# Ordering of the stage 2 value-row stores on the sync queue against the Pool engine's zeroing of the sampling buffers

A Trainium2 kernel in raw Bass, reviewed for correctness before it was run.

## The reference

~~~python
import jax
import jax.numpy as jnp
from jax import lax
import numpy as np
D_MODEL = 1024
BATCH = 1
SEQ = 512
DEPTH = 1
DEC_BATCH = 8
DEC_SEQ = 4
PAST_LEN = 2048
PAGE_SIZE = 128
HEAD_DIM = 64
ATTN_WIDTH = D_MODEL // 2
N_HEADS = ATTN_WIDTH // HEAD_DIM
CONV_WIDTH = D_MODEL - ATTN_WIDTH
CONV_K = 3
MIX_WIDTH = ATTN_WIDTH + CONV_WIDTH
IN_COLS = 3 * ATTN_WIDTH + 3 * CONV_WIDTH
BRANCHES = ((128, 1), (512, 4), (2048, 16))
W_MAX = 2048
Q_BLOCK = 128
ROPE_THETA = 10000.0
N_EXPERTS = 64
TOP_K = 8
N_GROUPS = 8
TOPK_GROUPS = 4
D_EXPERT = D_MODEL // 4
D_SHARED = D_EXPERT
ROUTED_SCALE = 2.5
MOE_BLOCK = 128
EPS = 1e-6
kernel_name = 'hymba_dilated_conv_moe_step'
def rms_norm(x, gain=None):
    xf = x.astype(jnp.float32)
    y = xf * lax.rsqrt(jnp.mean(xf * xf, axis=-1, keepdims=True) + EPS)
    if gain is not None:
        y = y * gain.astype(jnp.float32)
    return y.astype(x.dtype)
def rotary(x, pos):
    half = HEAD_DIM // 2
    inv_freq = ROPE_THETA ** (-jnp.arange(half, dtype=jnp.float32) / half)
    ang = pos.astype(jnp.float32)[:, None] * inv_freq[None, :]
    cos = jnp.cos(ang)[None, :, None, :]
    sin = jnp.sin(ang)[None, :, None, :]
    xf = x.astype(jnp.float32)
    x1, x2 = xf[..., :half], xf[..., half:]
    return jnp.concatenate([x1 * cos - x2 * sin, x2 * cos + x1 * sin], axis=-1).astype(x.dtype)
def _dilated_attention_seq(q, k_ext, v_ext, pos0):
    t = q.shape[0]
    qb = Q_BLOCK if t % Q_BLOCK == 0 else t
    n_blocks = t // qb
    scale = HEAD_DIM ** -0.5
    offsets = [jnp.arange(qb)[:, None] - d * jnp.arange(w // d + 1)[None, :] for (w, d) in BRANCHES]
    def one_block(blk):
        start = blk * qb
        q_blk = lax.dynamic_slice_in_dim(q, start, qb, axis=0)
        outs, lses = [], []
        for off in offsets:
            rows = W_MAX + start + off
            k_g = k_ext[rows]
            v_g = v_ext[rows]
            s = jnp.einsum('qhd,qjhd->hqj', q_blk, k_g, preferred_element_type=jnp.float32) * scale
            s = jnp.where((pos0 + rows >= 0)[None], s, -jnp.inf)
            m = jnp.max(s, axis=-1, keepdims=True)
            p = jnp.exp(s - m)
            den = jnp.sum(p, axis=-1)
            o = jnp.einsum('hqj,qjhd->qhd', p, v_g.astype(jnp.float32)) / jnp.transpose(den)[..., None]
            outs.append(o)
            lses.append(m[..., 0] + jnp.log(den))
        alpha = jax.nn.softmax(jnp.stack(lses), axis=0)
        alpha = jnp.transpose(alpha, (0, 2, 1))[..., None]
        out = alpha[0] * outs[0]
        for i in range(1, len(outs)):
            out = out + alpha[i] * outs[i]
        return out.astype(q.dtype)
    out = lax.map(one_block, jnp.arange(n_blocks))
    return out.reshape(t, N_HEADS, HEAD_DIM)
def dilated_attention(q, k_ext, v_ext, pos0):
    return lax.map(lambda a: _dilated_attention_seq(a[0], a[1], a[2], pos0), (q, k_ext, v_ext))
def moe_ffn(h, w_router, router_bias, w_exp_gate, w_exp_up, w_exp_down, w_sh_gate, w_sh_up, w_sh_down):
    n, d = h.shape
    scores = jax.nn.sigmoid(jnp.einsum('nd,de->ne', h, w_router, preferred_element_type=jnp.float32))
    sel = scores + router_bias.astype(jnp.float32)
    grp = jnp.sum(lax.top_k(sel.reshape(n, N_GROUPS, N_EXPERTS // N_GROUPS), 2)[0], axis=-1)
    _, gidx = lax.top_k(grp, TOPK_GROUPS)
    gmask = jnp.any(gidx[:, :, None] == jnp.arange(N_GROUPS)[None, None, :], axis=1)
    sel = jnp.where(jnp.repeat(gmask, N_EXPERTS // N_GROUPS, axis=1), sel, -jnp.inf)
    _, eidx = lax.top_k(sel, TOP_K)
    gate = jnp.take_along_axis(scores, eidx, axis=1)
    gate = gate / jnp.sum(gate, axis=-1, keepdims=True) * ROUTED_SCALE
    a = n * TOP_K
    e_flat = eidx.reshape(a)
    t_flat = jnp.repeat(jnp.arange(n, dtype=jnp.int32), TOP_K)
    g_flat = gate.reshape(a)
    order = jnp.argsort(e_flat)
    e_s, t_s, g_s = e_flat[order], t_flat[order], g_flat[order]
    sizes = jnp.bincount(e_flat, length=N_EXPERTS)
    padded = (sizes + MOE_BLOCK - 1) // MOE_BLOCK * MOE_BLOCK
    pad_end = jnp.cumsum(padded)
    pad_start = pad_end - padded
    grp_start = jnp.cumsum(sizes) - sizes
    dest = pad_start[e_s] + jnp.arange(a) - grp_start[e_s]
    n_blk = -(-(a + N_EXPERTS * (MOE_BLOCK - 1)) // MOE_BLOCK)
    m_rows = n_blk * MOE_BLOCK
    tok = jnp.zeros((m_rows,), jnp.int32).at[dest].set(t_s)
    gw = jnp.zeros((m_rows,), jnp.float32).at[dest].set(g_s)
    blk_e = jnp.minimum(jnp.searchsorted(pad_end, jnp.arange(n_blk) * MOE_BLOCK, side='right'), N_EXPERTS - 1)
    def expert_block(args):
        tb, gb, e = args
        xb = h[tb]
        hid = jax.nn.silu(xb @ w_exp_gate[e]) * (xb @ w_exp_up[e])
        return (hid @ w_exp_down[e]) * gb[:, None].astype(h.dtype)
    outs = lax.map(expert_block, (tok.reshape(n_blk, MOE_BLOCK), gw.reshape(n_blk, MOE_BLOCK), blk_e))
    routed = jnp.zeros_like(h).at[tok].add(outs.reshape(m_rows, d))
    shared = (jax.nn.silu(h @ w_sh_gate) * (h @ w_sh_up)) @ w_sh_down
    return routed + shared
def hybrid_layer(x, c, k_past, v_past, conv_past, start_pos, w_ada, b_ada, w_in, conv_w,
                 g_attn_out, g_conv_out, w_out, w_router, router_bias, w_exp_gate, w_exp_up,
                 w_exp_down, w_sh_gate, w_sh_up, w_sh_down):
    b, t, d = x.shape
    mod = (jax.nn.silu(c) @ w_ada + b_ada).reshape(b, 6, d)
    sh1, sc1, g1 = mod[:, 0, None, :], mod[:, 1, None, :], mod[:, 2, None, :]
    sh2, sc2, g2 = mod[:, 3, None, :], mod[:, 4, None, :], mod[:, 5, None, :]
    hmix = rms_norm(x) * (1.0 + sc1) + sh1
    proj = hmix @ w_in
    cuts = np.cumsum([ATTN_WIDTH] * 3 + [CONV_WIDTH] * 2).tolist()
    q, k, v, hc, gb, gc = jnp.split(proj, cuts, axis=-1)
    pos = start_pos + jnp.arange(t)
    q = rotary(q.reshape(b, t, N_HEADS, HEAD_DIM), pos)
    k = rotary(k.reshape(b, t, N_HEADS, HEAD_DIM), pos)
    v = v.reshape(b, t, N_HEADS, HEAD_DIM)
    pad = jnp.zeros((b, W_MAX - k_past.shape[1], N_HEADS, HEAD_DIM), x.dtype)
    k_ext = jnp.concatenate([pad, k_past.astype(x.dtype), k], axis=1)
    v_ext = jnp.concatenate([pad, v_past.astype(x.dtype), v], axis=1)
    attn = dilated_attention(q, k_ext, v_ext, start_pos - W_MAX).reshape(b, t, ATTN_WIDTH)
    u = gc * hc
    u_ext = jnp.concatenate([conv_past.astype(x.dtype), u], axis=1)
    conv = u_ext[:, 0:t] * conv_w[0]
    for i in range(1, CONV_K):
        conv = conv + u_ext[:, i:i + t] * conv_w[i]
    yconv = gb * conv
    mix = jnp.concatenate([rms_norm(attn, g_attn_out), rms_norm(yconv, g_conv_out)], axis=-1) @ w_out
    x = x + g1 * mix
    hff = rms_norm(x) * (1.0 + sc2) + sh2
    ff = moe_ffn(hff.reshape(b * t, d), w_router, router_bias, w_exp_gate, w_exp_up, w_exp_down,
                 w_sh_gate, w_sh_up, w_sh_down).reshape(b, t, d)
    x = x + g2 * ff
    return x, k, v, u_ext[:, -(CONV_K - 1):]
def setup_inputs(seed: int = 0) -> dict:
    key = jax.random.key(seed)
    ks = jax.random.split(key, 24)
    def nrm(k, shape, scale):
        return jax.random.normal(k, shape, jnp.float32) * scale
    d = D_MODEL
    buf = min(W_MAX, PAST_LEN)
    return {
        'x_prompt': nrm(ks[0], (BATCH, SEQ, d), 1.0),
        'x_sample': nrm(ks[1], (DEC_BATCH, DEC_SEQ, d), 1.0),
        'c_prompt': nrm(ks[2], (BATCH, d), 1.0),
        'c_sample': nrm(ks[3], (DEC_BATCH, d), 1.0),
        'cache_k': nrm(ks[4], (DEPTH, DEC_BATCH, buf, N_HEADS, HEAD_DIM), 1.0),
        'cache_v': nrm(ks[5], (DEPTH, DEC_BATCH, buf, N_HEADS, HEAD_DIM), 1.0),
        'state_conv': nrm(ks[6], (DEPTH, DEC_BATCH, CONV_K - 1, CONV_WIDTH), 1.0),
        'w_ada': nrm(ks[7], (DEPTH, d, 6 * d), 0.5 * d ** -0.5),
        'b_ada': nrm(ks[8], (DEPTH, 6 * d), 0.02),
        'w_in': nrm(ks[9], (DEPTH, d, IN_COLS), d ** -0.5),
        'conv_w': nrm(ks[10], (DEPTH, CONV_K, CONV_WIDTH), CONV_K ** -0.5),
        'g_attn_out': 1.0 + nrm(ks[11], (DEPTH, ATTN_WIDTH), 0.02),
        'g_conv_out': 1.0 + nrm(ks[12], (DEPTH, CONV_WIDTH), 0.02),
        'w_out': nrm(ks[13], (DEPTH, MIX_WIDTH, d), MIX_WIDTH ** -0.5),
        'w_router': nrm(ks[14], (DEPTH, d, N_EXPERTS), d ** -0.5),
        'router_bias': nrm(ks[15], (DEPTH, N_EXPERTS), 0.01),
        'w_exp_gate': nrm(ks[16], (DEPTH, N_EXPERTS, d, D_EXPERT), d ** -0.5),
        'w_exp_up': nrm(ks[17], (DEPTH, N_EXPERTS, d, D_EXPERT), d ** -0.5),
        'w_exp_down': nrm(ks[18], (DEPTH, N_EXPERTS, D_EXPERT, d), D_EXPERT ** -0.5),
        'w_sh_gate': nrm(ks[19], (DEPTH, d, D_SHARED), d ** -0.5),
        'w_sh_up': nrm(ks[20], (DEPTH, d, D_SHARED), d ** -0.5),
        'w_sh_down': nrm(ks[21], (DEPTH, D_SHARED, d), D_SHARED ** -0.5),
        'g_final': 1.0 + nrm(ks[22], (d,), 0.02),
    }
def reference(x_prompt, x_sample, c_prompt, c_sample, cache_k, cache_v, state_conv, w_ada, b_ada,
              w_in, conv_w, g_attn_out, g_conv_out, w_out, w_router, router_bias, w_exp_gate,
              w_exp_up, w_exp_down, w_sh_gate, w_sh_up, w_sh_down, g_final):
    bp, s, _ = x_prompt.shape
    bs = x_sample.shape[0]
    keep_p = min(W_MAX, s)
    xp, xs = x_prompt, x_sample
    kp_l, vp_l, cp_l, ks_l, vs_l, cs_l = [], [], [], [], [], []
    for l in range(DEPTH):
        empty_kv = jnp.zeros((bp, 0, N_HEADS, HEAD_DIM), x_prompt.dtype)
        zero_conv = jnp.zeros((bp, CONV_K - 1, CONV_WIDTH), x_prompt.dtype)
        xp, kp, vp, cp = hybrid_layer(
            xp, c_prompt, empty_kv, empty_kv, zero_conv, 0,
            w_ada[l], b_ada[l], w_in[l], conv_w[l], g_attn_out[l], g_conv_out[l], w_out[l],
            w_router[l], router_bias[l], w_exp_gate[l], w_exp_up[l], w_exp_down[l],
            w_sh_gate[l], w_sh_up[l], w_sh_down[l])
        xs, ksn, vsn, csn = hybrid_layer(
            xs, c_sample, cache_k[l], cache_v[l], state_conv[l], PAST_LEN,
            w_ada[l], b_ada[l], w_in[l], conv_w[l], g_attn_out[l], g_conv_out[l], w_out[l],
            w_router[l], router_bias[l], w_exp_gate[l], w_exp_up[l], w_exp_down[l],
            w_sh_gate[l], w_sh_up[l], w_sh_down[l])
        kp_l.append(kp[:, s - keep_p:])
        vp_l.append(vp[:, s - keep_p:])
        cp_l.append(cp)
        ks_l.append(ksn)
        vs_l.append(vsn)
        cs_l.append(csn)
    y_prompt = rms_norm(xp, g_final)
    y_sample = rms_norm(xs, g_final)
    return (y_prompt, y_sample, jnp.stack(kp_l), jnp.stack(vp_l), jnp.stack(cp_l),
            jnp.stack(ks_l), jnp.stack(vs_l), jnp.stack(cs_l))
_drawn_inputs = setup_inputs
def setup_inputs(seed=0):
    import zlib
    import numpy as np
    out = dict(_drawn_inputs(seed))
    spreads = {}
    factors = {'g_attn_out': 3.823, 'g_conv_out': 4.006, 'g_final': 2.812}
    for name, (base, spread) in spreads.items():
        noise = np.random.default_rng([zlib.crc32(name.encode()), seed]).standard_normal(out[name].shape)
        drawn = base * np.exp(spread * noise) if base else spread * noise
        out[name] = jnp.asarray(drawn.astype(out[name].dtype))
    for name, factor in factors.items():
        out[name] = (out[name] * factor).astype(out[name].dtype)
    return out
~~~

## The kernel before

This version failed with a semaphore race:

~~~text
SemaphoreRace: SP (I-988) increments semaphore 100:stored from 64 to 80 and is not ordered after Pool (I-1023)'s wait for it >= 64, which can be met by SP (I-88) (incremented it to 16), SP (I-89) (incremented it to 32), SP (I-92) (incremented it to 48), SP (I-93) (incremented it to 64) and also by SP (I-89) (incremented it to 32), SP (I-92) (incremented it to 48), SP (I-93) (incremented it to 64) and this update: on hardware the wait may pass after either.
~~~

Parts that the change does not touch are left out, as marked.

~~~python
import numpy as np
from contextlib import ExitStack
import concourse.bass as bass
from concourse import mybir
F32 = mybir.dt.float32
BF16 = mybir.dt.bfloat16
I32 = mybir.dt.int32
U32 = mybir.dt.uint32
ALU = mybir.AluOpType
ACT = mybir.ActivationFunctionType
AX = mybir.AxisListType
P = 128
D = 1024
KC = D // P
SEQ, DEC_B, DEC_T = 512, 8, 4
NS = DEC_B * DEC_T
NTOK = SEQ + NS
NPT = SEQ // P
NT = NPT + 1
HEADS, HD = 8, 64
W = HEADS * HD
WC = W // P
PAST, WIN = 2048, 512
WIN0 = PAST - WIN
SPARSE = WIN0 // 16
SK = WIN + 4 * SPARSE + NS
NE, TOPK, NGRP, GSZ = 64, 8, 8, 8
FE = 256
EPS = 1e-6
NADA, NIN = 12, 6
LANE = 64
LANES = P // LANE
QUEUES = 2 * LANES
MAXB = (NTOK * TOPK + NE * (LANE - 1)) // LANE
TRIPS = -(-MAXB // QUEUES)
TAB = QUEUES * TRIPS + 6 * LANES
OUTSIDE = 8192
BRANCHES = ((128, 1), (512, 4), (2048, 16))
C_ID, C_IOTA, C_ROUND, C_TRI, C_ONE = 0, 128, 256, 384, 512
C_LOW, C_VALID, C_MOD, C_DIV, C_TRIP, C_CQ, C_LP = 640, 704, 709, 710, 712, 746, 750
C_POW = C_LP + NT * 5
C_FOLD = C_POW + 1
C_AT = C_FOLD + NS
C_END = C_AT + LANES
A_PM, A_PN = 0, 512
A_SM = 1024
A_SN = A_SM + 2 * SK
A_BD = A_SN + 2 * SK
A_SEL = A_BD + W
A_END = A_SEL + 2 * NS
# ... lines 51 to 110 left out
def layer(nc, io):
    ctx = ExitStack()
    def sem(name):
        return ctx.enter_context(nc.semaphore(name))
    def keep(name, shape, dt=F32):
        return ctx.enter_context(nc.sbuf_tensor("sb_" + name, shape, dt))
    psum = ctx.enter_context(nc.psum_tensor("psum", [P, 8, 512], F32))
    mod_rows = nc.dram_tensor("mod_rows", (1 + DEC_B, 6 * D), F32, kind="Internal").ap()
    h_rows = nc.dram_tensor("h_rows", (NTOK, D), F32, kind="Internal").ap()
    sums = [nc.dram_tensor(f"sum{j}", (NTOK, D), F32, kind="Internal").ap() for j in range(LANES)]
# ... lines 121 to 141 left out
    def stage_1():
        st = ExitStack()
        def tmp(name, shape, dt=F32):
            return st.enter_context(nc.sbuf_tensor("sb_" + name, shape, dt))
# ... lines 146 to 181 left out
        TURN_C, TURN_STATE, TURN_MOD, TURN_TAIL = 1, 2, 3, 4
# ... lines 183 to 457 left out
                    for t in range(NPT):
                        n = j * NPT + t
                        v.wait_ge(proj, n + 1)
                        rotate(dst, psum[:, n % 3, :], t)
                        v.sem_inc(qk_ok, 1)
                        if t == 1:
                            v.wait_ge(merged, 4 + j)
                            rotate(dst, psum[0:NS, 6, :], NPT)
                            v.sem_inc(merge_read, 1)
            @block.tensor
            def _(pe):
                pe.wait_ge(cst_in, 16)
                pe.wait_ge(c_in, 32)
                for k in range(KC):
                    last = pe.transpose(psum[:, 0, 9 * k:9 * k + 9], c_sb[:, k * P:(k + 1) * P], ident[0:9, 0:9])
                last.then_inc(turned, 1)
                pe.wait_ge(cT_ok, 1)
                def modulation(slabs):
                    for n in slabs:
                        s, u = n // 4, n % 4
                        pe.wait_ge(slab_in[n % 3], 16 * (n // 3 + 1))
                        for k in (2 * u, 2 * u + 1):
                            for j in range(4):
                                last = pe.matmul(psum[32 * j:32 * (j + 1), ada_bank[s], :], cT[:, k, :],
                                                 slab[:, n % 3, k % 2, j * W:(j + 1) * W], start=(k == 0), stop=(k == KC - 1))
                        last.then_inc(slab_used, 1)
                def sample_strips(j):
                    if j:
                        pe.wait_ge(part_ok, j)
                    else:
                        pe.wait_ge(hT_v, NT + KC // 2 + 1)
                    for i in range(2):
                        for a in range(4):
                            k = 2 * a + i
                            last = pe.matmul(psum[32 * a:32 * (a + 1), 5, :], hT[:, k, SEQ:], ring[:, j % 3, k, :],
                                             start=(i == 0), stop=(i == 1))
                    last.then_inc(part_ps, 1)
                fold = cst[:, C_FOLD:C_FOLD + NS]
                def merge_turned(j):
                    pe.wait_ge(part_ok, j + 1)
                    if j:
                        pe.wait_ge(merge_read, j)
                    for c in range(WC):
                        last = pe.matmul(psum[:, 6, c * NS:(c + 1) * NS], part[:, c * P:(c + 1) * P], fold, start=True, stop=True)
                    last.then_inc(merged, 1)
                def merge_rows(j):
                    pe.wait_ge(part_ok, j + 1)
                    pe.wait_ge(merge_read, j)
                    pe.matmul(psum[0:NS, 6, :], fold, part[:, :], start=True, stop=True).then_inc(merged, 1)
                def conv_block(j):
                    pe.wait_ge(w_in[j % 3], 16 * (j // 3 + 1))
                    for m in range(WC):
                        i = j * WC + m
                        if i >= 2:
                            if i - 2 < WC:
                                pe.wait_ge(hc_ok, i - 1)
                            else:
                                pe.wait_ge(gcb_ok, i - 1 - WC)
                        for k in range(KC):
                            if i == 0:
                                pe.wait_ge((hT_v, hT_a)[k % 2], NT + k // 2 + 1)
                            last = pe.matmul(psum[:, 3 + i % 2, :], ring[:, j % 3, k, m * P:(m + 1) * P], hT[:, k, 0:SEQ],
                                             start=(k == 0), stop=(k == KC - 1))
                        last.then_inc(cmm, 1)
                        if m == 0:
                            sample_strips(j)
                        if m == 1:
                            merge_turned(j)
                modulation((0, 1))
                for t in range(NT):
                    r = rows(t)
                    pe.wait_ge(h_ok, t + 1)
                    for half in range(2):
                        i = 2 * t + half
                        if i >= 4:
                            pe.wait_ge((hT_a, hT_v)[half], t - 1)
                        for k in range(4):
                            kk = 4 * half + k
                            last = pe.transpose(psum[:, 3 + i % 4, k * P:k * P + r], xh[0:r, t, kk * P:(kk + 1) * P],
                                                ident[0:r, 0:r])
                        last.then_inc(hT_ps, 1)
                modulation((2, 3))
                pe.wait_ge(small_in, 7 * 16)
                for m in range(WC):
                    last = pe.transpose(psum[:, 7, 16 * m:16 * m + 16], state[:, m * P:(m + 1) * P], ident[0:16, 0:16])
                last.then_inc(turned, 1)
                pe.wait_ge(mod_ok, 1)
                for c in range(4):
                    last = pe.transpose(psum[:, 0, c * P:(c + 1) * P], mod[:, 0, c * P:(c + 1) * P], ident)
                last.then_inc(turned, 1)
                conv_block(0)
                modulation((4, 5, 6))
                conv_block(1)
                modulation((7,))
                pe.wait_ge(st_ok, 1)
                modulation((8, 9))
                conv_block(2)
                modulation((10, 11))
                pe.wait_ge(mod_ok, 2)
                pe.wait_ge(mt_ok, 1)
                for j in range(3):
                    n = 3 + j
                    pe.wait_ge(w_in[n % 3], 16 * (n // 3 + 1))
                    if j == 1:
                        pe.wait_ge(tail_ok, 1)
                        pe.wait_ge(gcb_ok, 2 * WC)
                        for m in range(WC):
                            last = pe.transpose(psum[0:18, 3, m * P:(m + 1) * P], tail[:, m, :], ident)
                        last.then_inc(turned, 1)
                        pe.wait_ge(sq_ok, 2 * WC)
                        pe.wait_ge(mod_ok, 3)
                        for t in range(NT):
                            for m in range(WC):
                                last = pe.matmul(psum[0:rows(t), 7, 64 + t:65 + t], hcT[:, m, t * P:t * P + rows(t)],
                                                 cst[:, C_ONE:C_ONE + 1], start=(m == 0), stop=(m == WC - 1))
                        last.then_inc(ssq_ps, 1)
                    for t in range(NPT):
                        i = j * NPT + t
                        if i >= 3:
                            if i - 3 < 2 * NPT:
                                pe.wait_ge(qk_ok, i - 2)
                            else:
                                pe.wait_ge(v_ok, i - 2 - 2 * NPT)
                        for k in range(KC):
                            last = pe.matmul(psum[:, i % 3, :], hT[:, k, t * P:(t + 1) * P], ring[:, n % 3, k, :],
                                             start=(k == 0), stop=(k == KC - 1))
                        last.then_inc(proj, 1)
                        if t == 0:
                            sample_strips(n)
                        if t == 1:
                            merge_rows(n)
        st.close()
    wout_conv_in, wout_attn_in, shared_in = sem("wout_conv_in"), sem("wout_attn_in"), sem("shared_in")
    def gate_up_of(w):
        return w[:, 0:KC * 2 * FE].rearrange("p (a k n) -> p k a n", a=2, k=KC)
    def down_of(w):
        return w[:, KC * 2 * FE:].rearrange("p (k n) -> p k n", k=2)
    def load_gate_up(eng, dst, gate, up_, signal):
        for a, src in enumerate((gate, up_)):
            eng.dma_start(dst[:, a * KC * FE:(a + 1) * KC * FE],
                          src.rearrange("(p k) n -> p (k n)", p=P)).then_inc(signal, 16)
    def load_down(eng, dst, down, signal):
        eng.dma_start(dst[:, KC * 2 * FE:], down.rearrange("(p k) n -> p (k n)", p=P)).then_inc(signal, 16)
    def stage_2():
        st = ExitStack()
        def tmp(name, shape, dt=F32):
            return st.enter_context(nc.sbuf_tensor("sb_" + name, shape, dt))
        k_sb, v_sb = keeps["k"], keeps["v"]
        q_sb = attn
        masks = tmp("masks", [P, A_END])
        qT = tmp("qT", [P, WC, SEQ])
        kT = tmp("kT", [P, WC, SEQ])
        kTn = tmp("kTn", [P, WC, NS])
        qz = tmp("qz", [P, WC, DEC_B, HEADS * DEC_T])
        probs = tmp("probs", [P, 3, SEQ])
        pT = tmp("pT", [P, 2, SEQ])
        nmax = tmp("nmax", [P, NPT * HEADS])
        den = tmp("den", [P, NPT * HEADS])
        rden = tmp("rden", [P, NPT * HEADS])
        sp0 = tmp("s_probs", [P, SK])
        sp_of = (sp0[:, :], pT[:, :, :].rearrange("p a n -> p (a n)")[:, 0:SK])
        spT = tmp("s_pT", [P, 2, 9, P])
        snm = tmp("s_nm", [P, 2, 4])
        sden = tmp("s_den", [P, 2, 2])
        om = probs[:, 0:2, :]
        keyT = (qT, kT)
        UNITS = 2 * WC
        ring = stream[:, :].rearrange("p (s t n) -> p s t n", s=12, t=4)
        phases = [(kind, g, half) for kind in "kv" for g in range(2) for half in range(2)]
        wout = stream[:, 4 * 4096:6 * 4096].rearrange("p (k n) -> p k n", k=KC)
        masks_in = sem("s2_masks_in")
        row_in = [sem(f"s2_rows{i}") for i in range(3)]
        zeroed, turn_ps, turn_ok, new_ps, new_ok = (sem(f"s2_{n}") for n in
                                                    ("zeroed", "turn_ps", "turn_ok", "new_ps", "new_ok"))
        sc, sc_read, exp_ok, p_ok = (sem(f"s2_{n}") for n in ("sc", "sc_read", "exp_ok", "p_ok"))
        pT_ps, pT_ok, pv, pv_read = (sem(f"s2_{n}") for n in ("pT_ps", "pT_ok", "pv", "pv_read"))
        kt_ps, kt_a, kt_v, ssc = (sem(f"s2_{n}") for n in ("kt_ps", "kt_a", "kt_v", "ssc"))
        ssc_read, sexp, sp_ok = (sem(f"s2_{n}") for n in ("ssc_read", "sexp", "sp_ok"))
        spt_ps, spt_a, spt_v, spv, om_ok, fold = (sem(f"s2_{n}") for n in
                                                  ("spt_ps", "spt_a", "spt_v", "spv", "om_ok", "fold"))
        v_step = sem("s2_v_step")
        def arrived(eng, kind, g, half):
            j = phases.index((kind, g, half))
            eng.wait_ge(row_in[j % 3], 64 * (j // 3 + 1))
            return [ring[:, 4 * (j % 3) + b] for b in range(4)]
        def load_phase(eng, j):
            kind, g, half = phases[j]
            for b in range(4):
                c = io["cache_" + kind][0, 4 * g + b].rearrange("r h d -> r (h d)")
                dst = ring[:, 4 * (j % 3) + b]
                if half:
                    eng.dma_start(dst[0:SPARSE], c[0:WIN0, :].rearrange("(j s) n -> j s n", s=16)[:, 0:4, :]).then_inc(row_in[j % 3], 16)
                else:
                    eng.dma_start(dst, c[WIN0:, :].rearrange("(p t) n -> p t n", t=4)).then_inc(row_in[j % 3], 16)
        with nc.Block() as block:
            @block.sync
            def _(sp):
                sp.dma_start(masks[:, :], io["masks"]).then_inc(masks_in, 16)
                for j in range(len(phases)):
                    if j == 3:
                        store_rows(sp, "v", v_sb)
                    if j >= 3:
                        kind, g, half = phases[j - 3]
                        if kind == "k":
                            sp.wait_ge(kt_ps, 4 * WC * (2 * g + half + 1))
                        else:
                            sp.wait_ge(spv, 2 * g + half + 1)
                    load_phase(sp, j)
                sp.wait_ge(spv, 2)
                w_out = io["w_out"][0].rearrange("(k p) n -> p k n", p=P)
                sp.dma_start(wout[:, WC:, :], w_out[:, WC:, :]).then_inc(wout_conv_in, 16)
                sp.dma_start(wout[:, 0:WC, :], w_out[:, 0:WC, :]).then_inc(wout_attn_in, 16)
                sp.wait_ge(stored, 6 * 16)
            @block.gpsimd
            def _(pool):
                pool.memset(qz[:, :, :, :], 0.0).then_inc(zeroed, 1)
                pool.wait_ge(stored, 4 * 16)
                pool.memset(spT[:, :, 8, :], 0.0).then_inc(zeroed, 1)
            @block.scalar
            def _(act):
                for i in range(2 * WC):
                    act.wait_ge(turn_ps, i + 1)
                    act.copy((qT, kT)[i % 2][:, i // 2, :], psum[:, 4 + i % 2, :]).then_inc(turn_ok, 1)
                N = NPT * HEADS
                for n in range(N + 2):
                    if n < N:
                        act.wait_ge(sc_read, n + 1)
                        w = (n // HEADS + 1) * P
                        act.activation(probs[:, n % 3, 0:w], probs[:, n % 3, 0:w], ACT.Exp,
                                       bias=nmax[:, n:n + 1], scale=-1.0).then_inc(exp_ok, 1)
                    m = n - 2
                    if m >= 0:
                        act.wait_ge(pT_ps, m + 1)
                        if m >= 2:
                            act.wait_ge(pv, m - 1)
                        w = (m // HEADS + 1) * P
                        act.copy(pT[:, m % 2, 0:w], psum[:, 4 + m % 2, 0:w]).then_inc(pT_ok, 1)
                def take_keys(e):
                    w = 4 * SPARSE if e // WC % 2 else WIN
                    if e >= 2:
                        act.wait_ge(ssc, e - 1)
                    for b in (0, 2):
                        act.wait_ge(kt_ps, 4 * e + b + 1)
                        act.copy(keyT[e % 2][:, b, 0:w], psum[:, b, 0:w]).then_inc(kt_a, 1)
                def exponent(g):
                    act.wait_ge(ssc_read, g + 1)
                    act.activation(sp_of[g], sp_of[g], ACT.Exp, bias=snm[:, g, 2:3], scale=-1.0).then_inc(sexp, 1)
                for e in range(2 * UNITS):
                    take_keys(e)
                    if e == UNITS + 1:
                        exponent(0)
                exponent(1)
                for g in range(2):
                    act.wait_ge(spt_ps, g + 1)
                    act.copy(spT[:, g, 0:4, :], psum[:, 3 * g, :].rearrange("p (t n) -> p t n", t=4)).then_inc(spt_a, 1)
            @block.vector
            def _(v):
                n_step = [0]
                def step(ins):
                    n_step[0] += 1
                    ins.then_inc(v_step, 1)
                def settle():
                    v.wait_ge(v_step, n_step[0])
                v.wait_ge(zeroed, 1)
                v.wait_ge(new_ps, 2)
                for h in range(HEADS):
                    lo = (h % 2) * HD
                    step(v.tensor_copy(qz[lo:lo + HD, h // 2, :, h * DEC_T:(h + 1) * DEC_T],
                                       psum[lo:lo + HD, 6, (h // 2) * NS:(h // 2 + 1) * NS].rearrange("p (b t) -> p b t", b=DEC_B)))
                step(v.tensor_copy(kTn[:, :, :], psum[:, 7, 0:WC * NS].rearrange("p (c n) -> p c n", c=WC)))
                settle()
                v.sem_inc(new_ok, 1)
                v.wait_ge(masks_in, 16)
                N = NPT * HEADS
                def finish_tile(i):
                    v.wait_ge(pv, HEADS * (i + 1))
                    step(v.reciprocal(rden[:, i * HEADS:(i + 1) * HEADS], den[:, i * HEADS:(i + 1) * HEADS]))
                    settle()
                    v.tensor_tensor(attn[:, i, :].rearrange("p (h d) -> p h d", h=HEADS),
                                    psum[:, 6 + i % 2, :].rearrange("p (h d) -> p h d", h=HEADS),
                                    rden[:, i * HEADS:(i + 1) * HEADS].unsqueeze(2).broadcast_to([P, HEADS, HD]),
                                    ALU.mult).then_inc(pv_read, 1)
                for n in range(N + 1):
                    if n < N:
                        i = n // HEADS
                        w, a = (i + 1) * P, (NPT - 1 - i) * P
                        v.wait_ge(sc, n + 1)
                        if n >= 3:
                            v.wait_ge(pT_ps, n - 2)
                        v.tensor_tensor_reduce(probs[:, n % 3, 0:w], psum[:, n % 3, 0:w], masks[:, A_PN + a:A_PN + 512],
                                               -HD ** -0.5, 3e38, ALU.add, ALU.min, nmax[:, n:n + 1]).then_inc(sc_read, 1)
                    if n >= 1:
                        m = n - 1
                        i = m // HEADS
                        w, a = (i + 1) * P, (NPT - 1 - i) * P
                        v.wait_ge(exp_ok, m + 1)
                        v.tensor_tensor_reduce(probs[:, m % 3, 0:w], probs[:, m % 3, 0:w], masks[:, A_PM + a:A_PM + 512],
                                               1.0, 0.0, ALU.mult, ALU.add, den[:, m:m + 1]).then_inc(p_ok, 1)
                    if n % HEADS == 5 and n > HEADS:
                        v.wait_ge(p_ok, n)
                        finish_tile(n // HEADS - 1)
                v.wait_ge(p_ok, N)
                finish_tile(NPT - 1)
                v.wait_ge(pv_read, NPT)
                for t in range(NPT):
                    step(v.tensor_tensor_reduce(probs[:, 2, :], attn[:, t, :], attn[:, t, :], 1.0, 0.0,
                                                ALU.mult, ALU.add, attn_sq[:, t:t + 1]))
                    settle()
                def take_keys(e):
                    w = 4 * SPARSE if e // WC % 2 else WIN
                    if e >= 2:
                        v.wait_ge(ssc, e - 1)
                    for b in (1, 3):
                        v.wait_ge(kt_ps, 4 * e + b + 1)
                        v.tensor_copy(keyT[e % 2][:, b, 0:w], psum[:, b, 0:w]).then_inc(kt_v, 1)
                def read_scores(g):
                    v.wait_ge(ssc, UNITS * (g + 1))
                    for j, (a, b) in enumerate(((0, WIN), (WIN, SK))):
                        step(v.tensor_tensor_reduce(sp_of[g][:, a:b], psum[:, 4 + 2 * g + j, 0:b - a],
                                                    masks[:, A_SN + g * SK + a:A_SN + g * SK + b],
                                                    -HD ** -0.5, 3e38, ALU.add, ALU.min, snm[:, g, j:j + 1]))
                    settle()
                    v.tensor_tensor(snm[:, g, 2:3], snm[:, g, 0:1], snm[:, g, 1:2], ALU.min).then_inc(ssc_read, 1)
                def weigh(g):
                    v.wait_ge(sexp, g + 1)
                    v.tensor_tensor_reduce(sp_of[g], sp_of[g], masks[:, A_SM + g * SK:A_SM + (g + 1) * SK],
                                           1.0, 0.0, ALU.mult, ALU.add, sden[:, g, 0:1]).then_inc(sp_ok, 1)
                for e in range(2 * UNITS):
                    take_keys(e)
                    if e == UNITS:
                        read_scores(0)
                    if e == UNITS + 2:
                        weigh(0)
                read_scores(1)
                v.wait_ge(zeroed, 2)
                def take_turned(g):
                    sparse, new = (1, 2) if g == 0 else (6, 7)
                    v.wait_ge(spt_ps, g + 1)
                    v.tensor_copy(spT[0:SPARSE, g, 4:8, :], psum[0:SPARSE, sparse, :].rearrange("p (t n) -> p t n", t=4)).then_inc(spt_v, 1)
                    v.tensor_copy(spT[0:NS, g, 8, :], psum[0:NS, new, 0:P]).then_inc(spt_v, 1)
                take_turned(0)
                weigh(1)
                take_turned(1)
                v.wait_ge(sp_ok, 2)
                step(v.reciprocal(sden[:, :, 1], sden[:, :, 0]))
                settle()
                for g in range(2):
                    v.wait_ge(spv, 2 * (g + 1))
                    v.scalar_tensor_tensor(om[:, g, :], psum[:, 4 + g, :], sden[:, g, 1:2], masks[:, A_BD:A_BD + W],
                                           ALU.mult, ALU.mult).then_inc(om_ok, 1)
                v.wait_ge(fold, 1)
                v.tensor_copy(attn[0:NS, NPT, :], psum[0:NS, 0, :])
            @block.tensor
            def _(pe):
                for j, src in enumerate((q_sb, k_sb)):
                    for c in range(WC):
                        last = pe.transpose(psum[:, 6 + j, c * NS:(c + 1) * NS], src[0:NS, NPT, c * P:(c + 1) * P],
                                            ident[0:NS, 0:NS])
                    last.then_inc(new_ps, 1)
                for i in range(2 * WC):
                    if i >= 2:
                        pe.wait_ge(turn_ok, i - 1)
                    for t in range(NPT):
                        last = pe.transpose(psum[:, 4 + i % 2, t * P:(t + 1) * P],
                                            (q_sb, k_sb)[i % 2][:, t, (i // 2) * P:(i // 2 + 1) * P], ident)
                    last.then_inc(turn_ps, 1)
                pe.wait_ge(turn_ok, 2 * WC)
                N = NPT * HEADS
                for n in range(N + 3):
                    if n < N:
                        i, h = n // HEADS, n % HEADS
                        lo = (h % 2) * HD
                        if n >= 3:
                            pe.wait_ge(sc_read, n - 2)
                        pe.matmul(psum[:, n % 3, 0:(i + 1) * P], qT[lo:lo + HD, h // 2, i * P:(i + 1) * P],
                                  kT[lo:lo + HD, h // 2, 0:(i + 1) * P], start=True, stop=True).then_inc(sc, 1)
                    m = n - 2
                    if 0 <= m < N:
                        pe.wait_ge(p_ok, m + 1)
                        if m >= 2:
                            pe.wait_ge(pT_ok, m - 1)
                        for t in range(m // HEADS + 1):
                            last = pe.transpose(psum[:, 4 + m % 2, t * P:(t + 1) * P], probs[:, m % 3, t * P:(t + 1) * P], ident)
                        last.then_inc(pT_ps, 1)
                    m = n - 3
                    if m >= 0:
                        i, h = m // HEADS, m % HEADS
                        pe.wait_ge(pT_ok, m + 1)
                        if m == 0:
                            pe.wait_ge(new_ok, 1)
                        if h == 0 and i >= 2:
                            pe.wait_ge(pv_read, i - 1)
                        for t in range(i + 1):
                            last = pe.matmul(psum[:, 6 + i % 2, h * HD:(h + 1) * HD], pT[:, m % 2, t * P:(t + 1) * P],
                                             v_sb[:, t, h * HD:(h + 1) * HD], start=(t == 0), stop=(t == i))
                        last.then_inc(pv, 1)
                pe.wait_ge(pv_read, NPT)
                def turn_keys(e):
                    g, sparse, c = e // UNITS, e // WC % 2, e % WC
                    keys = arrived(pe, "k", g, sparse)
                    for b in range(4):
# ... lines 859 to 921 left out
    def stage_3():
        st = ExitStack()
        def tmp(name, shape, dt=F32):
            return st.enter_context(nc.sbuf_tensor("sb_" + name, shape, dt))
# ... lines 926 to 975 left out
        names = ("x_in bc_in small_in ams rs an_ok aT_ps aT_ok prod_c prod_a tc_ok x2_ok ms h2_ok h2_ps h2_sb logit "
                 "ex_ok zeroed mask_ok cnt_ps blk_ok tab_ps tab_ok table_ok consts_ok "
                 "ssil shid sht "
                 "list_mm list_ok oh_ok token_ok now_ok xt_ps xt_a xt_v gu sil_ok hid_ok ht_ps ht_ok dn out_lo out_hi pick_ok go").split()
# ... lines 980 to 987 left out
        ROUNDS = -(-TRIPS // 3)
# ... lines 989 to 1080 left out
        with nc.Block() as block:
            @block.sync
            def _(sp):
# ... lines 1084 to 1111 left out
                def down_weights(i, c):
                    b, here = 6 * i + c, dn_in[c % 2]
                    for j in range(LANES):
# ... lines 1115 to 1118 left out
                        with sp.If(new < 1):
                            sp.wait_ge(s["dn"], 2 * b - 2 + DN0)
                            sp.sem_inc(here, 16)
                sp.wait_ge(s["zeroed"], 4)
                for t in range(NT):
                    sp.dma_start(sums[1][t * P:t * P + rows(t), :], nothing[0:rows(t), :]).then_inc(sum_init[1], 16)
# ... lines 1125 to 1141 left out
            def _(pool):
# ... lines 1143 to 1148 left out
                inverse_root(ss[0:NS, 1, NPT:], ss[0:NS, 0, NPT:])
                pool.memset(table[:, :, :, :].rearrange("p t e c -> p (t e c)"), 0.0).then_inc(s["zeroed"], 1)
                pool.wait_ge(s["zeroed"], 1)
                for t in range(NT):
                    pool.tensor_copy(table[:, t, :, 0:3],
# ... lines 1154 to 1158 left out
                pool.wait_ge(s["prod_a"], NT)
                pool.memset(cf[:, 0:1152], 0.0).then_inc(s["zeroed"], 1)
                pool.memset(scores, 1.0).then_inc(s["zeroed"], 1)
                pool.wait_ge(s["h2_ok"], NT)
                pool.memset(nothing, 0.0).then_inc(s["zeroed"], 1)
                for n in range(2):
                    pool.wait_ge(h_out[n], 16 * (3 - n))
                pool.memset(xg[:, :, :], 0.0).then_inc(s["zeroed"], 1)
                last_row = pool.to_reg(NTOK - 1)
                pool.wait_ge(s["zeroed"], 5)
                for c in range(3):
                    gather(pool, 0, c, last_row)
# ... lines 1171 to 1206 left out
            def _(act):
# ... lines 1208 to 1239 left out
                act.wait_ge(s["logit"], NT)
                act.wait_ge(s["zeroed"], 4)
                act.activation(scores[:, 0:NPT, :], psum[:, 1, 0:NPT * NE].rearrange("p (t e) -> p t e", t=NPT), ACT.Exp, scale=-1.0)
                act.activation(scores[0:NS, NPT, :], psum[0:NS, 1, NPT * NE:NT * NE], ACT.Exp, scale=-1.0).then_inc(s["ex_ok"], 1)
# ... lines 1244 to 1685 left out
    keeps = {n: kv.enter_context(nc.sbuf_tensor("sb_" + n, [P, NT, W], F32)) for n in "kv"}
# ... lines 1687 to 1691 left out
_INS = ['x_prompt', 'x_sample', 'c_prompt', 'c_sample', 'cache_k', 'cache_v', 'state_conv', 'w_ada', 'b_ada',
        'w_in', 'conv_w', 'g_attn_out', 'g_conv_out', 'w_out', 'w_router', 'router_bias', 'w_exp_gate',
        'w_exp_up', 'w_exp_down', 'w_sh_gate', 'w_sh_up', 'w_sh_down', 'g_final']
_OUTS = {'y_prompt': (1, SEQ, D), 'y_sample': (DEC_B, DEC_T, D),
# ... lines 1696 to 1698 left out
def build(nc, shapes):
    io = {n: nc.dram_tensor(n, s, F32, kind="ExternalInput").ap() for n, s in shapes.items()}
    io |= {n: nc.dram_tensor(n, s, F32, kind="ExternalOutput").ap() for n, s in _OUTS.items()}
# ... lines 1702 to 1713 left out
~~~

## The change

Stage 2 stores the new value rows from the sync queue while it streams the cache in, and counts them on `stored`, the semaphore that stage 1's four stores already use. Pool waits for those four stores before it zeroes the last block of `spT`. The change makes the sync queue wait until both Pool memsets are done before it issues the value stores, so that the count Pool waits for can come only from stage 1. The loads of the first three cache phases are still issued ahead of that wait.

~~~diff
--- before.py
+++ after.py
@@ -654,8 +654,9 @@
             def _(sp):
                 sp.dma_start(masks[:, :], io["masks"]).then_inc(masks_in, 16)
                 for j in range(len(phases)):
                     if j == 3:
+                        sp.wait_ge(zeroed, 2)
                         store_rows(sp, "v", v_sb)
                     if j >= 3:
                         kind, g, half = phases[j - 3]
                         if kind == "k":
~~~

## The check

The check is the build for the chip, then a run in the instruction-level simulator with its race detector on. The run must end, and the outputs must be finite and agree with the reference within bounds. The ways it can end:

A. it passes
B. a data race: two accesses to the same memory (SBUF, PSUM or DRAM) that nothing orders, a PSUM bank conflict among them
C. a semaphore race: a wait that different increments can meet, or an increment or clear that is not ordered with a wait and can change what the wait sees
D. deadlock or hang: instructions wait on each other for ever, whether the build finds the cycle, the simulator stops, or the run times out
E. NaN or inf turns up in an output or on the way
F. wrong values: finite, but they differ from the reference by more than the check allows
G. a read of memory that was never written or still holds another tile's data, or an access out of bounds
H. the build refuses the kernel: no space, an operand or instruction that the hardware rules do not allow, or a check of the builder such as low-precision accumulation
I. the chip stops the program with an error

## The review, before the run

**`stored`, the reported race.** Four stage 1 DMAs take it to 64, and `store_rows(sp, "v", v_sb)` adds two more, giving the 96 of `sp.wait_ge(stored, 6 * 16)`. Pool's `pool.wait_ge(stored, 4 * 16)` was ambiguous because a value store could finish before one of the four. The Trainium skill's DMA page describes this case: DMAs in flight on one semaphore can fill each other's count.

Now SP waits for `zeroed` 2 first. The second `zeroed` increment hangs on `pool.memset(spT[:, :, 8, :], 0.0)`, which follows Pool's wait in Pool's program order. The chain is Pool wait, memset, increment, SP wait, value stores. Both updates, 64 to 80 and 80 to 96, come after the wait. Only the four stage 1 stores can meet 64, and 96 needs all six.

**`zeroed`.** This is `s2_zeroed`, created before the Block and visible in the SP closure. Stage 3's `s["zeroed"]` is a separate semaphore. It has two increments, both by Pool and in order. Waits for 1 (Vector) and 2 (Vector, now SP) each have one possible set of producers. It never passes 2, so a second reader does no harm.

**Deadlock.** SP blocks at `j == 3` until Pool has done both memsets. Pool's `qz` memset waits for nothing in stage 2. Its second memset needs `stored` 64, and the earlier message names the four producers as I-88, I-89, I-92 and I-93. Those were issued before this Block's SP code (the value store is I-988), so Pool needs nothing that SP issues after the new wait. PE and Vector can start: `masks` and phases 0 to 2 are issued ahead of it. No cycle.

**Cache ring.** Phase j puts 4 × 16 = 64 on `row_in[j % 3]`, matching `64 * (j // 3 + 1)`. Phase 3 reuses phase 0's slots after `kt_ps` 4 × 4 × 1 = 16, which is four key units of four increments. Phase 7 reuses phase 4's after `spv` 1. The new wait only delays phase 3 and later, and those guards stay.

**`wout` over the ring.** Words 16384 to 24575 are slots 8 to 11, used by phases 2 and 5. `sp.wait_ge(spv, 2)` covers phase 5, which is (v, 0, 1). Unchanged and sound.

**`v_sb`.** It is written in stage 1 and lives in `keeps`. In stage 2 the visible accesses are the store and the PE reads. The later store is still awaited by `stored` 96 before SP's part of the Block ends.

**`spT`.** Pool zeroes block 8 after the stage 1 stores. Vector writes after `v.wait_ge(zeroed, 2)`. ACT writes blocks 0 to 3 only after all `take_keys`. The last of those depend on phase 3 rows, which SP now loads after `zeroed` 2. The change adds an ordering path here and removes none.

**Values, shapes, space.** No arithmetic, address, dtype or allocation changes. One wait on an existing semaphore adds no semaphore and no memory.

**Least trust.** The earlier run stopped when the value store signalled, which is early in stage 2, so that run verified nothing of the later attention or stage 3. Stage 2 buffers lie over freed stage 1 temporaries, and only Pool's second memset waits explicitly for the stage 1 stores. If a stored stage 1 buffer also lies under something written earlier without that order, such as `probs`, `sp0` or `snm`, the detector could report a data race. The allocation of stage 1 is not visible. `qz` is written without the wait, but that memset precedes Pool's wait and the earlier run raised no data race on it. Nothing visible shows such an overlap, and the placement of the wait at `spT` suggests the overlap was worked out. Another `stored` wait in hidden code is also possible but unlikely to conflict.

Chances: A 0.76, B 0.09, C 0.06, D 0.02, E 0.01, F 0.03, G 0.01, H 0.01, I 0.01.

Forecast: A.

## The result

The version passed the check.

## Why

The earlier run decides most of this. The two versions differ by one line, `sp.wait_ge(zeroed, 2)`. The version without it was reported as "SP (I-988) increments semaphore 100:stored from 64 to 80 and is not ordered after Pool (I-1023)'s wait for it >= 64". The version with it passed.

**The count on `stored`.** The message names four SP increments, I-88, I-89, I-92 and I-93, that take `stored` to 64. It also says that the wait can be met "by SP (I-89) (incremented it to 32), SP (I-92) (incremented it to 48), SP (I-93) (incremented it to 64) and this update". Before the change, nothing kept the first value store from signalling ahead of one of the four earlier stores.

The new order is one chain:

- Pool passes `pool.wait_ge(stored, 4 * 16)`.
- Pool then runs `pool.memset(spT[:, :, 8, :], 0.0).then_inc(zeroed, 1)`, which makes `zeroed` 2.
- SP then passes `sp.wait_ge(zeroed, 2)`.
- SP then issues `store_rows(sp, "v", v_sb)`.

Every later increment of `stored` therefore comes after Pool's wait, and only the four named stores can meet 64. The final `sp.wait_ge(stored, 6 * 16)` needs 96, which fits two further stores of 16 each. The body of `store_rows` is left out, so the two are read off the 96.

**The value 2.** Pool increments `zeroed` twice, and its wait stands between the two memsets. A wait for 1 would be met by the `qz` memset, ahead of Pool's wait. The value store would then stay unordered with that wait, and the same report would be expected (not run). A wait for 3 would never be met by the printed increments (not run).

**No cycle.** In code order, SP waits at `j == 3`, before its value stores; Pool waits between its two memsets. SP waits for Pool's second memset, and Pool waits for `stored` at 64. The four increments named in the message supply that 64 without the value stores, which start at 80. Had Pool asked for `5 * 16`, SP would have waited for Pool and Pool for SP's own value store, which is a hang (not run).

**The other queue work.** `masks` and phases 0, 1 and 2 are issued ahead of the new wait. PE and Vector can therefore start while SP is held. From phase 3 on, the guards on `kt_ps` and `spv` stand as before. Phase 3 still waits for `kt_ps` at 4 × 4 × 1 = 16, and phase 7 for `spv` at 1. A delay on SP only makes those loads later.

**`zeroed` with one more reader.** In the printed stage 2 code only Pool increments it and nothing clears it. Vector's waits for 1 and 2 keep their meaning.

**What the evidence does not settle.** The pass shows that later attention and stage 3 hold in that run, but the excerpt does not explain them line by line. Which stage 1 buffer, if any, Pool's wait protects cannot be seen, because stage 1's allocation is left out. The time SP loses at the new wait was not shown. A wait on `stored` at 64 by SP itself is another possible repair; whether the detector would accept it is not run.

## On a chip

The new order is a chain of semaphores and does not depend on DMA timing. The Trainium skill's page "DMA: Bandwidth & Descriptors" says that an increment of 16 is complete only when all the data has landed, so four full stores make 64 a true count on a chip as well. Nothing shown is a chip run, so the cost of holding the sync queue and the behaviour of the rest of the kernel there stay open.

## The review in hindsight

The forecast was right. The deciding step was "The chain is Pool wait, memset, increment, SP wait, value stores", followed by the check that Pool's 64 comes from I-88, I-89, I-92 and I-93. The first part closes the race, and the second rules out the hang that a new wait between two queues could bring.

The review takes comfort from the earlier run in "the earlier run raised no data race on it", for `qz`. The chance left for a data race rested on hidden allocation, not on a line that could be read, and the review said so.

## What to carry to other kernels

When DMAs on one semaphore serve both an intermediate wait and a later total, check that no DMA beyond the intermediate count can signal ahead of one that the wait counts, for instance because it is issued only after that wait has passed. A signal attached to work that follows the wait in the waiter's own program can carry that order back to the issuing queue. Choose the value that only the later work can reach, and confirm that the waiter's count does not need the very increments being held back, or the repair becomes a deadlock.
